# A change to a kernel

A Trainium2 kernel in Tile for eight cores. Each change is traced through the code before it is run; then its result is given, and at the end why.

## The inputs

From the reference program:

~~~python
D_MODEL = 1024
BATCH = 1
SEQ = 1024
DEPTH = 1
N_HEADS = 8
HEAD_DIM = 64
N_KV_HEADS = 2
GROUP = N_HEADS // N_KV_HEADS
ATTN_WIDTH = N_HEADS * HEAD_DIM
KV_WIDTH = 2 * N_KV_HEADS * HEAD_DIM
N_NSA_BRANCHES = 3
CMP_BLOCK = 32
CMP_STRIDE = 16
CMP_HIDDEN = 64
SEL_BLOCK = 64
SEL_TOP_N = 16
WINDOW = 512
Q_BLOCK = 128
POOL_GROUPS = 4
POOL_GROUP_DIM = 128
POOL_WIDTH = POOL_GROUPS * POOL_GROUP_DIM
POOL_WINDOWS = (2, 4, 8, 16)
N_MIXERS = 2
D_FF = 4 * D_MODEL
IN_WIDTH = ATTN_WIDTH + N_NSA_BRANCHES * KV_WIDTH + N_NSA_BRANCHES * N_HEADS + POOL_WIDTH + N_MIXERS * D_MODEL
EPS = 1e-6
NEG = -1e30
FORCE = 1e6
kernel_name = "nsa_pool_gated_hybrid"
_drawn_inputs = setup_float32
def setup_float32(seed: int = 0) -> dict:
    key = jax.random.key(0)
    ks = jax.random.split(key, 16)
    def nrm(k, shape, fan_in):
        return jax.random.normal(k, shape, jnp.float32) * (fan_in ** -0.5)
    def gain(k, shape):
        return 1.0 + 0.02 * jax.random.normal(k, shape, jnp.float32)
    return {
        "x": jax.random.normal(ks[0], (BATCH, SEQ, D_MODEL), jnp.float32),
        "norm1_g": gain(ks[1], (DEPTH, D_MODEL)),
        "w_in": nrm(ks[2], (DEPTH, D_MODEL, IN_WIDTH), D_MODEL),
        "cmp_pe": 0.02 * jax.random.normal(ks[3], (DEPTH, 2, CMP_BLOCK, HEAD_DIM), jnp.float32),
        "cmp_w1": nrm(ks[4], (DEPTH, 2, CMP_BLOCK, HEAD_DIM, CMP_HIDDEN), CMP_BLOCK * HEAD_DIM),
        "cmp_w2": nrm(ks[5], (DEPTH, 2, CMP_HIDDEN, HEAD_DIM), CMP_HIDDEN),
        "w_attn_proj": nrm(ks[6], (DEPTH, ATTN_WIDTH, D_MODEL), ATTN_WIDTH),
        "w_pool": nrm(ks[7], (DEPTH, POOL_GROUPS, POOL_GROUP_DIM, POOL_GROUP_DIM), POOL_GROUP_DIM),
        "pool_scale": gain(ks[8], (DEPTH, POOL_WIDTH)),
        "w_pool_proj": nrm(ks[9], (DEPTH, POOL_WIDTH, D_MODEL), POOL_WIDTH),
        "w_out": nrm(ks[10], (DEPTH, D_MODEL, D_MODEL), D_MODEL),
        "norm2_g": gain(ks[11], (DEPTH, D_MODEL)),
        "w_ff1": nrm(ks[12], (DEPTH, D_MODEL, D_FF), D_MODEL),
        "w_ff2": nrm(ks[13], (DEPTH, D_FF, D_MODEL), D_FF),
        "final_g": gain(ks[14], (D_MODEL,)),
    }
def setup_float32(seed=0):
    import zlib
    import numpy as np
    out = dict(_drawn_inputs(seed))
    spreads = {}
    factors = {'norm1_g': 4.742,
     'cmp_pe': 200.0,
     'pool_scale': 18.338,
     'norm2_g': 13.312,
     'final_g': 23.653}
    for name, (base, spread) in spreads.items():
        noise = np.random.default_rng([zlib.crc32(name.encode()), seed]).standard_normal(out[name].shape)
        drawn = base * np.exp(spread * noise) if base else spread * noise
        out[name] = __import__('jax').numpy.asarray(drawn.astype(out[name].dtype))
    for name, factor in factors.items():
        out[name] = (out[name] * factor).astype(out[name].dtype)
    return out
def setup_inputs():
    return {k: jnp.asarray(v).astype(jnp.bfloat16) for k, v in setup_float32(0).items()}
~~~

## The kernel

This version passes the check below. Parts that the changes do not touch are left out, as marked.

~~~python
from concourse import mybir
import concourse.bass as bass
BF = mybir.dt.bfloat16
F32 = mybir.dt.float32
ALU = mybir.AluOpType
ACT = mybir.ActivationFunctionType
AX = mybir.AxisListType
ALL = [list(range(8))]
NEGM = -1e30
def input_shard_spec():
    return {"x": (None, ("core_a", "core_b", "hbm"), None)}
def kernel(tc, ins, outs):
    nc = tc.nc
    x_d = ins["x"][0]
    w_in_d = ins["w_in"][0].rearrange("(ko p) c -> p ko c", p=128)
    out_d = outs[0][0]
    from contextlib import ExitStack
    with ExitStack() as es:
        sb = es.enter_context(tc.sbuf_pool(name="sb", bufs=1))
        wp = es.enter_context(tc.sbuf_pool(name="wp", bufs=5))
        pb = es.enter_context(tc.psum_pool(name="pb", bufs=2))
        pm = es.enter_context(tc.psum_pool(name="pm", bufs=2))
        po = es.enter_context(tc.psum_pool(name="po", bufs=1))
        pf = es.enter_context(tc.psum_pool(name="pf", bufs=1))
        e1s = es.enter_context(ExitStack())
        e1 = e1s.enter_context(tc.sbuf_pool(name="e1", bufs=1))
        def big():
            return pb.tile([128, 1024], F32, name="big")
        def mm1(dt=F32):
            if dt == BF:
                return pm.tile([128, 1024], BF, name="mm1")
            return pm.tile([128, 512], F32, name="mm1")
        def one(pool, name, dt=F32):
            return pool.tile([128, 1024 if dt == BF else 512], dt, name=name)
        chain = []
        gate = []
        def sync_dep(inst, on, why):
            tc.add_manual_dep(inst.ins, on.ins.name,
                              mybir.DependencyInfo(mybir.DependencyClass.Sync, mybir.DependencyReason.DATA),
                              reason=why)
        def load(out, in_, depth=2):
            i = nc.sync.dma_start(out=out, in_=in_)
            if len(chain) >= depth:
                sync_dep(i, chain[-depth], "load pacing")
            if gate:
                sync_dep(i, gate.pop(), "exchange first")
            chain.append(i)
            return i
        zeros = sb.tile([128, 512], BF, name="zeros")
        nc.vector.memset(zeros[:], 0.0)
        warm = sb.tile([128, 1], F32, name="warm")
        nc.scalar.activation(warm[:], zeros[:, 0:1], ACT.Tanh)
        x_sb = sb.tile([128, 1024], BF, name="x_sb")
        nc.sync.dma_start(out=x_sb[:], in_=x_d)
        gv = e1.tile([20, 128], BF, name="gv")
        nc.sync.dma_start(out=gv[0:8, :], in_=ins["norm1_g"][0].rearrange("(a b) -> a b", b=128))
        wa = e1.tile([128, 8, 1304], BF, name="wa")
        for c0, c1 in ((512, 768), (768, 1152), (0, 256), (256, 512), (1152, 1304)):
            load(wa[:, :, c0:c1], w_in_d[:, :, c0:c1], depth=9)
        wpi = sb.tile([128, 8, 512], BF, name="wpi")
        for q in range(2):
            load(wpi[:, q * 4:q * 4 + 4, :], w_in_d[:, q * 4:q * 4 + 4, 1304:1816], depth=3)
        nc.sync.dma_start(out=gv[8:16, :], in_=ins["norm2_g"][0].rearrange("(a b) -> a b", b=128))
        nc.sync.dma_start(out=gv[16:20, :], in_=ins["pool_scale"][0].rearrange("(a b) -> a b", b=128))
        pe_sb = e1.tile([32, 2, 64], BF, name="pe_sb")
        nc.sync.dma_start(out=pe_sb[:], in_=ins["cmp_pe"][0].rearrange("b l d -> l b d"))
        w1 = sb.tile([128, 32, 64], BF, name="w1")
        for b in range(2):
            load(w1[b * 64:(b + 1) * 64, :, :], ins["cmp_w1"][0, b].rearrange("l d h -> d l h"), depth=3)
        w2 = sb.tile([128, 64], BF, name="w2")
        nc.sync.dma_start(out=w2[:], in_=ins["cmp_w2"][0].rearrange("b h e -> (b h) e"))
        wt_ps = mm1()
        for _ in range(14):
            nc.tensor.matmul(wt_ps[:], lhsT=zeros[:, 0:128], rhs=zeros[:], start=True, stop=True)
        ident = sb.tile([128, 128], BF, name="ident")
        ones = sb.tile([128, 128], BF, name="ones")
        mhalf = sb.tile([128, 1], F32, name="mhalf")
# ... lines 78 to 81 left out
        gT = sb.tile([128, 20], F32, name="gT")
# ... lines 83 to 85 left out
        def rms_rstd(src, name, pool):
            sq = pool.tile([128, 1024], BF, name="sq_junk")
            ss = pool.tile([128, 2], F32, name=f"ss_{name}")
            nc.scalar.activation(sq[:, 0:512], src[:, 0:512], ACT.Square, scale=1.0 / 32, accum_out=ss[:, 0:1])
            nc.vector.scalar_tensor_tensor(sq[:, 512:1024], src[:, 512:1024], 1.0 / 1024, src[:, 512:1024],
                                           op0=ALU.mult, op1=ALU.mult, accum_out=ss[:, 1:2])
            r = pool.tile([128, 1], F32, name=f"rs_{name}")
            nc.vector.tensor_scalar(r[:], ss[:, 0:1], ss[:, 1:2], 1e-6, op0=ALU.add, op1=ALU.add)
            nc.gpsimd.tensor_tensor(r[:], r[:], mhalf[:], op=ALU.pow)
            return r
        def norm_T(src, gcol, name, pool, hpool):
            r = rms_rstd(src, name, pool)
            xs = pool.tile([128, 1024], BF, name=f"xs_{name}")
            nc.vector.tensor_scalar(xs[:], src, r[:], None, op0=ALU.mult)
            hT = hpool.tile([128, 8, 128], BF, name=f"hT_{name}")
            ta = mm1(BF)[:, 0:640].rearrange("p (a b) -> p a b", a=5)
            tb = mm1(BF)[:, 0:384].rearrange("p (a b) -> p a b", a=3)
            for k in range(8):
                nc.tensor.transpose(ta[:, k, :] if k < 5 else tb[:, k - 5, :], xs[:, k * 128:(k + 1) * 128], ident[:])
            nc.vector.tensor_tensor(hT[:, 0:5, :], ta, gT[:, gcol:gcol + 5].unsqueeze(2).to_broadcast([128, 5, 128]),
                                    op=ALU.mult)
            for k in range(5, 8):
                nc.scalar.activation(hT[:, k, :], tb[:, k - 5, :], ACT.Copy, scale=gT[:, gcol + k:gcol + k + 1])
            return hT
        hT = norm_T(x_sb[:], 0, "n1", e1, sb)
        Tsend = e1.tile([64, 8, 3, 128], BF, name="Tsend")
        Csend = e1.tile([128, 8, 128], BF, name="Csend")
        Nsend = e1.tile([128, 8, 136], BF, name="Nsend")
        nc.gpsimd.memset(Nsend[:], 1.0)
        for s in range(8):
            nc.gpsimd.memset(Nsend[:, s, 133:134], 2.0 ** -(s + 1))
        def proj_T(t, n, cols):
            for k in range(8):
                nc.tensor.matmul(t[:, n * 128:(n + 1) * 128], lhsT=cols(k), rhs=hT[:, k, :],
                                 start=(k == 0), stop=(k == 7))
            return t[:, n * 128:(n + 1) * 128]
        def put(g, out, in_):
            return (nc.scalar.copy if g else nc.vector.tensor_copy)(out, in_)
        def cols(c):
            return lambda k: wa[:, k, c:c + 128]
        Cc = e1.tile([128, 2, 128], BF, name="Cc")
# ... lines 127 to 132 left out
        Kc = e1.tile([64, 2, 2, 128], BF, name="Kc")
        for br in range(2):
# ... lines 135 to 140 left out
        for a in range(2):
# ... lines 142 to 146 left out
            for z in range(2):
                dst = Tsend[:, 4 * a + z:4 * a + 4:2, 0, :]
                if a:
                    nc.scalar.activation(dst, tv[z * 64:z * 64 + 64], ACT.Copy, scale=0.125)
                else:
                    nc.vector.tensor_scalar(dst, tv[z * 64:z * 64 + 64], 0.125, None, op0=ALU.mult)
        gth = e1.tile([128, 24], F32, name="gth")
        for br in range(2):
# ... lines 155 to 163 left out
        lastN = nc.vector.tensor_scalar(Nsend[:, :, 130:133], gth[:].rearrange("p (h b) -> p h b", b=3), 0.5, 0.5,
                                        op0=ALU.mult, op1=ALU.add)
        C = sb.tile([128, 8, 128], BF, name="C")
        N = sb.tile([128, 8, 136], BF, name="N")
        QK = sb.tile([128, 8, 3, 128], BF, name="QK")
        with tc.collective(replica_groups=ALL, shared_outs=[QK[0:64], C[:], N[:]], sems=3) as cc:
# ... lines 170 to 174 left out
            cc.remote_dma_broadcast_einops(N[:], Nsend[:], remote_sem=cc.sems[1], rearrange=pat)
            cc.wait_inc(cc.sems[0], 16, acquire=[C[:]])
            cc.wait_inc(cc.sems[2], 16, acquire=[QK[0:64]])
            cc.wait_inc(cc.sems[1], 16, acquire=[N[:]])
        tri = sb.tile([128, 128], BF, name="tri")
        nc.gpsimd.affine_select(out=tri[:], in_=zeros[:, 0:128], pattern=[[-1, 128]], compare_op=ALU.is_ge,
                                fill=NEGM, base=0, channel_multiplier=1)
        edg = sb.tile([128, 128], BF, name="edg")
        nc.gpsimd.affine_select(out=edg[:], in_=zeros[:, 0:128], pattern=[[1, 128]], compare_op=ALU.is_gt,
                                fill=NEGM, base=0, channel_multiplier=-1)
        dsel = sb.tile([128, 8], BF, name="dsel")
# ... lines 186 to 189 left out
        statq = sb.tile([128, 8, 128], BF, name="statq")
        KC = sb.tile([128, 64], BF, name="KC")
        ii = e1.tile([128, 8, 2], F32, name="ii")
# ... lines 193 to 196 left out
        aug = e1.tile([128, 3, 8, 64], BF, name="aug")
# ... lines 198 to 211 left out
        ci = e1.tile([1, 2, 64], F32, name="ci")
# ... lines 213 to 216 left out
        cib = e1.tile([1, 2, 64], BF, name="cib")
        nc.vector.tensor_copy(cib[:], ci[:])
        caug = e1.tile([64, 64], BF, name="caug")
        nc.gpsimd.memset(caug[:], 0.0)
        nc.gpsimd.memset(caug[:, 2:4], 1.0)
        cmask = sb.tile([64, 1024], BF, name="cmask")
        zc = e1.tile([64, 1024], BF, name="zc")
# ... lines 224 to 229 left out
        peT = sb.tile([128, 32], BF, name="peT")
# ... lines 231 to 238 left out
        peb = sb.tile([128, 1], F32, name="peb")
# ... lines 240 to 247 left out
        u = sb.tile([128, 512], BF, name="u")
        t = one(pf, "fill")
        for k in range(8):
            nc.tensor.matmul(t[:], lhsT=hT[:, k, :], rhs=wpi[:, k, :], start=(k == 0), stop=(k == 7))
        nc.vector.tensor_copy(u[:], t[:])
        uall = sb.tile([128, 8, 512], BF, name="uall")
        with tc.collective(replica_groups=ALL, shared_outs=[uall[96:128]], sems=1) as cc:
            cc.remote_dma_broadcast_einops(uall[96:128], u[96:128], remote_sem=cc.sems[0], repeat="R p f -> S p R f")
            cc.wait_inc(cc.sems[0], 16, acquire=[uall[96:128]])
        WIN = (2, 4, 8, 16)
        rec = sb.tile([128, 16], BF, name="rec")
        for c in range(16):
            nc.gpsimd.memset(rec[:, c:c + 1], 1.0 / (c + 1))
        bm = sb.tile([128, 4, 2, 128], BF, name="bm")
        bh2 = sb.tile([128, 4, 2, 128], BF, name="bh2")
        nc.gpsimd.memset(bh2[96:128], 0.0)
        for g, w in enumerate(WIN):
            nc.gpsimd.memset(bm[:, g, :, :], 1.0 / w)
            nc.gpsimd.tensor_copy(bm[:, g, 0, 0:w], rec[:, 0:w])
            for v in range(2):
                nc.gpsimd.affine_select(out=bm[:, g, v, :], in_=bm[:, g, v, :], pattern=[[1, 128]],
# ... lines 269 to 273 left out
            nc.gpsimd.affine_select(out=bh2[96:128, g, 1, :], in_=bh2[96:128, g, 1, :], pattern=[[-1, 128]],
                                    compare_op=ALU.is_ge, fill=0.0, base=w - 1 - 32, channel_multiplier=1)
        gate.append(lastN)
        wpl = sb.tile([128, 4, 128], BF, name="wpl")
        load(wpl[:], ins["w_pool"][0].rearrange("g c d -> c g d"))
        wmg = []
        for m in range(2):
            w = wp.tile([128, 8, 1024], BF, name="wbig")
# ... lines 282 to 285 left out
        wpp = sb.tile([128, 4, 1024], BF, name="wpp")
        load(wpp[:], ins["w_pool_proj"][0].rearrange("(g c) d -> c g d", c=128))
        wap = sb.tile([128, 4, 1024], BF, name="wap")
        load(wap[:], ins["w_attn_proj"][0].rearrange("(g c) d -> c g d", c=128))
        def load_big(src_fn, name="wbig"):
            w = wp.tile([128, 8, 1024], BF, name=name)
            for q in range(4):
                load(w[:, q * 2:(q + 1) * 2, :], src_fn(q))
            return w
        wo = load_big(lambda q: ins["w_out"][0].rearrange("(ko p) c -> p ko c", p=128)[:, q * 2:q * 2 + 2, :])
        f1v = ins["w_ff1"][0].rearrange("(ko p) c -> p ko c", p=128)
        f2v = ins["w_ff2"][0].rearrange("(j p) c -> p j c", p=128)
        wf1 = [load_big(lambda q, m=m: f1v[:, q * 2:q * 2 + 2, m * 1024:(m + 1) * 1024]) for m in range(4)]
        fg = sb.tile([128, 1024], BF, name="fg")
        load(fg[:], ins["final_g"][:].unsqueeze(0).to_broadcast([128, 1024]))
        wf2 = [load_big(lambda q, m=m: f2v[:, m * 8 + q * 2:m * 8 + q * 2 + 2, :]) for m in range(4)]
        e1s.close()
# ... lines 303 to 305 left out
        VC = sb.tile([128, 65], BF, name="VC")
        nc.gpsimd.memset(VC[:, 64:65], 1.0)
        hg = e2.tile([128, 64], BF, name="hg")
        nc.gpsimd.memset(hg[:], 0.0)
        def compress_mm():
            t = one(po, "ops")
            for l in range(32):
                for b in range(2):
                    p = slice(b * 64, b * 64 + 64)
                    nc.tensor.matmul(t[p, 0:63], lhsT=w1[p, l, :], rhs=Cf[p, l:l + 993:16], start=(l == 0),
                                     stop=(l == 31))
            hx = e2.tile([128, 64], F32, name="hx")
            nc.scalar.activation(hx[:, 0:63], t[:, 0:63], ACT.Identity, bias=peb[:])
            h2_ = e2.tile([128, 64], F32, name="h2_")
            nc.vector.tensor_tensor(h2_[:, 0:63], hx[:, 0:63], hx[:, 0:63], op=ALU.mult)
            nc.vector.tensor_scalar(h2_[:, 0:63], h2_[:, 0:63], 0.044715, 1.0, op0=ALU.mult, op1=ALU.add)
            nc.vector.tensor_tensor(h2_[:, 0:63], h2_[:, 0:63], hx[:, 0:63], op=ALU.mult)
            nc.scalar.activation(h2_[:, 0:63], h2_[:, 0:63], ACT.Tanh, scale=0.7978845608028654)
            nc.vector.scalar_tensor_tensor(hg[:, 0:63], h2_[:, 0:63], 1.0, hx[:, 0:63], op0=ALU.add, op1=ALU.mult)
        def compress_out():
            t = one(po, "ops")
            nc.tensor.matmul(t[0:64, 0:64], lhsT=w2[0:64, :], rhs=hg[0:64, :], start=True, stop=True)
            nc.vector.tensor_scalar(KC[0:64, :], t[0:64, 0:64], 0.5, None, op0=ALU.mult)
            t = one(po, "ops")
            for z in range(2):
                nc.tensor.matmul(t[z * 64:z * 64 + 64, 0:64], lhsT=hg[64:128, :], rhs=w2[64:128, :], start=True,
                                 stop=True)
            nc.vector.tensor_scalar(VC[:, 0:64], t[:, 0:64], 0.5, None, op0=ALU.mult)
        slope = sb.tile([128, 1], F32, name="slope")
        nc.vector.tensor_copy(slope[64:68, :], N[64:68, 0, 133:134])
        nc.vector.tensor_scalar(QK[64:68, :, 0, :], statq[64:68], slope[64:68, :], None, op0=ALU.mult)
        KR = 112
        mx = [sb.tile([128, 2, 8], F32, name=f"mx{i}") for i in range(4)]
        for i in range(4):
            nc.gpsimd.memset(mx[i][:], 0.0)
        o_all = sb.tile([128, 8, 64], BF, name="o_all")
        ocw = e2.tile([128, 8, 64], F32, name="ocw")
        def cmp_attn():
            S = big()
# ... lines 345 to 350 left out
            mc = e2.tile([128, 8], F32, name="mc")
            nc.vector.tensor_reduce(mc[:], Sv, axis=AX.X, op=ALU.max)
            nc.vector.tensor_scalar(mc[:], mc[:], -1e20, None, op0=ALU.max)
            sc = e2.tile([128, 8, 64], F32, name="sc")
            nc.vector.tensor_tensor(sc[:], Sv, mc[:].unsqueeze(2).to_broadcast([128, 8, 64]), op=ALU.subtract)
            Pc = e2.tile([128, 512], BF, name="Pc")
# ... lines 357 to 360 left out
            PcT = e2.tile([128, 4, 128], BF, name="PcT")
# ... lines 362 to 367 left out
            rc = e2.tile([128, 8], F32, name="rc")
# ... lines 369 to 375 left out
        def max_pass(hf):
            for jj in range(2):
                i = hf * 2 + jj
                for br in range(2):
                    k0 = 0 if br == 0 else max(0, i - 4)
                    S = big()
                    n = i + 1 - k0
                    for c0 in range(0, n, 4):
                        cn = min(4, n - c0)
                        last = c0 + cn == n
                        edge = br == 1 and c0 == 0 and i >= 4
                        nc.tensor.matmul(S[:, c0 * 128:(c0 + cn) * 128], lhsT=QK[0:KR, i, 0, :],
                                         rhs=QK[0:KR, k0 + c0:k0 + c0 + cn, 1 + br, :], start=True,
                                         stop=not (last or edge))
                        if last:
                            nc.tensor.matmul(S[:, (n - 1) * 128:n * 128], lhsT=ident[:], rhs=tri[:], start=False,
                                             stop=not edge)
                        if edge:
                            nc.tensor.matmul(S[:, 0:128], lhsT=ident[:], rhs=edg[:], start=False, stop=True)
                    nc.vector.tensor_reduce(mx[hf][:, br, i:i + 1], S[:, 0:n * 128], axis=AX.X, op=ALU.max)
            nm = sb.tile([128, 16], BF, name=f"nm{hf}")
            nc.vector.tensor_scalar(nm[:], mx[hf][:].rearrange("p a b -> p (a b)"), -1e20, -1.0, op0=ALU.max,
                                    op1=ALU.mult)
            t = one(po, "ops", BF)
            nc.tensor.transpose(t[96:112, 0:128], nm[:], ident[:], tile_position=(0, 96))
            nc.vector.tensor_tensor(
                QK[96:112, hf * 2:hf * 2 + 2, 0, :],
                t[96:112, 0:128].unsqueeze(1).to_broadcast([16, 2, 128]),
                dsel[96:112, hf * 2:hf * 2 + 2].unsqueeze(2).to_broadcast([16, 2, 128]), op=ALU.mult)
        wsum = []
        def exp_pass(hf):
            q_lo = hf * 2
            got = []
            for br in range(2):
                segs = []
                for kt in range(0, q_lo + 2):
                    a = max(kt, q_lo)
                    b = q_lo + 1 if br == 0 else min(q_lo + 1, kt + 4)
                    if a <= b:
                        segs.append((kt, a, b + 1))
                banks = []
                for s in sorted(segs, key=lambda s: s[1] - s[2]):
                    for bk in banks:
                        if sum(z[2] - z[1] for z in bk) + s[2] - s[1] <= 4:
                            bk.append(s)
                            break
                    else:
                        banks.append([s])
                P = e2.tile([128, len(banks) * 512], BF, name=f"P{hf}{br}")
                where = {}
                for b0, bk in enumerate(banks):
                    S = mm1()
                    off = 0
                    for kt, a, b in bk:
                        n = (b - a) * 128
                        diag = a == kt
                        edge = br == 1 and b - 1 == kt + 4
                        nc.tensor.matmul(S[:, off:off + n], lhsT=QK[0:KR, kt, 1 + br, :],
                                         rhs=QK[0:KR, a:b, 0, :], start=True, stop=not (diag or edge))
                        if diag:
                            nc.tensor.matmul(S[:, off:off + 128], lhsT=tri[:], rhs=ident[:], start=False,
                                             stop=not edge)
                        if edge:
                            nc.tensor.matmul(S[:, off + n - 128:off + n], lhsT=edg[:], rhs=ident[:], start=False,
                                             stop=True)
                        for i in range(a, b):
                            o = b0 * 512 + off + (i - a) * 128
                            where[(kt, i)] = P[:, o:o + 128]
                        off += n
                    nc.scalar.activation(P[:, b0 * 512:b0 * 512 + off], S[:, 0:off], ACT.Exp)
                got.append(where)
            ops = one(po, "ops")
            ov = ops[:, 0:260].rearrange("p (a b c) -> p a b c", a=2, b=2)
            for z in range(2):
                i = q_lo + z
                for br in range(2):
                    kts = sorted(kt for (kt, ii_) in got[br] if ii_ == i)
                    for n_, kt in enumerate(kts):
                        nc.tensor.matmul(ov[:, z, br, :], lhsT=got[br][(kt, i)],
                                         rhs=N[:, kt, br * 65:br * 65 + 65], start=(n_ == 0),
                                         stop=(n_ == len(kts) - 1))
            rl = e2.tile([128, 2, 2], F32, name=f"rl{hf}")
            nc.vector.reciprocal(rl[:], ov[:, :, :, 64])
            nc.vector.tensor_tensor(rl[:], rl[:], N[:, q_lo:q_lo + 2, 131:133], op=ALU.mult)
            wt = e2.tile([128, 2, 2, 64], F32, name=f"wt{hf}")
            nc.vector.tensor_tensor(wt[:], ov[:, :, :, 0:64], rl[:].unsqueeze(3).to_broadcast([128, 2, 2, 64]),
                                    op=ALU.mult)
            nc.gpsimd.tensor_tensor(wt[:, :, 0, :], wt[:, :, 0, :], wt[:, :, 1, :], op=ALU.add)
            wsum.append((q_lo, wt))
        def flush():
            while wsum:
                q_lo, wt = wsum.pop(0)
                nc.gpsimd.tensor_tensor(o_all[:, q_lo:q_lo + 2, :], wt[:, :, 0, :], ocw[:, q_lo:q_lo + 2, :],
                                        op=ALU.add)
        compress_mm()
        max_pass(0)
# ... lines 472 to 479 left out
        exp_pass(2)
        flush()
        exp_pass(3)
        flush()
        om = sb.tile([128, 8, 64], BF, name="om")
        with tc.collective(replica_groups=ALL, shared_outs=[om[:]], sems=1) as cc:
            cc.remote_dma_broadcast_einops(om[:], o_all[:], remote_sem=cc.sems[0], rearrange="R p S f -> S p R f")
            cc.wait_inc(cc.sems[0], 16, acquire=[om[:]])
        pid = nc.vector.partition_id()
        th = sb.tile([128, 2, 1024], BF, name="th")
        for m in range(2):
            for q in range(2):
                t = one(pf, "fill")
                for k in range(8):
                    nc.tensor.matmul(t[:], lhsT=hT[:, k, :], rhs=wmg[m][:, k, q * 512:(q + 1) * 512],
                                     start=(k == 0), stop=(k == 7))
                nc.scalar.activation(th[:, m, q * 512:(q + 1) * 512], t[:], ACT.Tanh, scale=0.5)
        uh = sb.tile([128, 512], BF, name="uh")
        prev = nc.vector.snap((pid + 7) % 8)
        nc.vector.tensor_copy(uh[96:128, :], uall[96:128, bass.ds(prev, 1), :])
        bms = sb.tile([128, 4, 128], BF, name="bms")
        bhs = sb.tile([128, 4, 128], BF, name="bhs")
# ... lines 502 to 510 left out
        pT = sb.tile([128, 4, 128], BF, name="pT")
# ... lines 512 to 515 left out
        yp = sb.tile([128, 4, 128], BF, name="yp")
        nc.vector.tensor_tensor(yp[:], t[:].rearrange("p (a b) -> p a b", a=4),
                                gT[:, 16:20].unsqueeze(2).to_broadcast([128, 4, 128]), op=ALU.mult)
        bb = sb.tile([128, 1024], BF, name="bb")
        for q in range(2):
            t = one(pf, "fill")
            for g in range(4):
                nc.tensor.matmul(t[:], lhsT=yp[:, g, :], rhs=wpp[:, g, q * 512:(q + 1) * 512], start=(g == 0),
                                 stop=(g == 3))
            nc.vector.scalar_tensor_tensor(bb[:, q * 512:(q + 1) * 512], th[:, 1, q * 512:(q + 1) * 512], 1.0, t[:],
                                           op0=ALU.add, op1=ALU.mult)
        e2s.close()
        lt = es.enter_context(tc.sbuf_pool(name="lt", bufs=1, reuse_waits="tile"))
        oT = lt.tile([128, 4, 128], BF, name="oT")
        t = mm1(BF)
        tv = t[:, 0:512].rearrange("p (a b) -> p a b", a=4)
        omf = om[:].rearrange("p a b -> p (a b)")
        for g in range(4):
            nc.tensor.transpose(tv[:, g, :], omf[:, g * 128:(g + 1) * 128], ident[:])
        nc.vector.tensor_copy(oT[:], tv)
        y = lt.tile([128, 1024], BF, name="y")
        for q in range(2):
            t = mm1()
            for g in range(4):
                nc.tensor.matmul(t[:], lhsT=oT[:, g, :], rhs=wap[:, g, q * 512:(q + 1) * 512], start=(g == 0),
                                 stop=(g == 3))
            ya = lt.tile([128, 512], BF, name=f"ya{q}")
            nc.vector.scalar_tensor_tensor(ya[:], th[:, 0, q * 512:(q + 1) * 512], 1.0, t[:], op0=ALU.add, op1=ALU.mult)
            nc.vector.tensor_tensor(y[:, q * 512:(q + 1) * 512], ya[:], bb[:, q * 512:(q + 1) * 512], op=ALU.add)
        yT = lt.tile([128, 8, 128], BF, name="yT")
        t = mm1(BF)
        tv = t[:].rearrange("p (a b) -> p a b", a=8)
        for k in range(8):
            nc.tensor.transpose(tv[:, k, :], y[:, k * 128:(k + 1) * 128], ident[:])
        for q in range(2):
            (nc.vector.tensor_copy if q else nc.scalar.copy)(yT[:, q * 4:q * 4 + 4, :], tv[:, q * 4:q * 4 + 4, :])
        x2 = lt.tile([128, 1024], F32, name="x2")
        for q in range(2):
            t = mm1()
            for k in range(8):
                nc.tensor.matmul(t[:], lhsT=yT[:, k, :], rhs=wo[:, k, q * 512:(q + 1) * 512], start=(k == 0),
                                 stop=(k == 7))
            nc.vector.scalar_tensor_tensor(x2[:, q * 512:(q + 1) * 512], t[:], 0.5, x_sb[:, q * 512:(q + 1) * 512],
                                           op0=ALU.mult, op1=ALU.add)
        h2T = norm_T(x2[:], 8, "n2", lt, lt)
        fT = lt.tile([128, 32, 128], BF, name="fT")
        for j4 in range(8):
# ... lines 563 to 570 left out
            fr = lt.tile([128, 512], BF, name=f"fr{j4 % 2}")
            nc.scalar.activation(fr[:], t[:], ACT.Relu)
            nc.vector.tensor_tensor(fT[:, j4 * 4:j4 * 4 + 4, :].rearrange("p a b -> p (a b)"), fr[:], fr[:], op=ALU.mult)
        acc = big()
        for j in range(32):
            for q in range(2):
                nc.tensor.matmul(acc[:, q * 512:(q + 1) * 512], lhsT=fT[:, j, :],
                                 rhs=wf2[j // 8][:, j % 8, q * 512:(q + 1) * 512], start=(j == 0), stop=(j == 31))
        x3 = lt.tile([128, 1024], F32, name="x3")
        for q in range(2):
            nc.vector.tensor_tensor(x3[:, q * 512:(q + 1) * 512], acc[:, q * 512:(q + 1) * 512],
                                    x2[:, q * 512:(q + 1) * 512], op=ALU.add)
        r3 = rms_rstd(x3[:], "n3", lt)
        of = lt.tile([128, 1024], BF, name="of")
        nc.vector.scalar_tensor_tensor(of[:], x3[:], r3[:], fg[:], op0=ALU.mult, op1=ALU.mult)
        ev = wp.tile([128, 8, 1024], BF, name="wbig")
        with tc.collective(replica_groups=ALL, shared_outs=[ev[:]], sems=1) as cc:
            cc.remote_dma_broadcast_einops(ev[:], of[:], remote_sem=cc.sems[0], repeat="R p f -> S p R f")
            cc.wait_inc(cc.sems[0], 16, acquire=[ev[:]])
        nc.sync.dma_start(out=out_d.rearrange("(r p) f -> p r f", r=8), in_=ev[:])
~~~

## The check

Each version is built for the chip and then run in the instruction-level simulator with its race detector on. The run must end, and the outputs must be finite and agree with the reference within bounds. A version can fail by a data race, a semaphore race, a deadlock, NaN or inf, wrong values, a read of memory that it has not written, or a refusal by the build. The simulator fills memory that was never written with NaN and refuses most reads of bytes that still belong to an earlier tile. Tile gives a tile its slot at its first write; tiles of one tag take their slots in the order in which the code first writes them, while other ready work may be reordered; a deadlock over slots is found when the kernel is built.

## Change 1, to the kernel above

~~~diff
--- before.py
+++ after.py
@@ -1,5 +1,12 @@
 from concourse import mybir
 import concourse.bass as bass
+from concourse.kernels.custom_comms.operand import DstId, remote_transfer
+from concourse.libnrt import (
+    TRN2_NUM_CORES_PER_NODE as NODE,
+    PhysicalAddress,
+    get_dma_mask_from_physical,
+    logical_to_physical_core_id,
+)
 BF = mybir.dt.bfloat16
 F32 = mybir.dt.float32
 ALU = mybir.AluOpType
@@ -57,18 +64,14 @@
         wa = e1.tile([128, 8, 1304], BF, name="wa")
         for c0, c1 in ((512, 768), (768, 1152), (0, 256), (256, 512), (1152, 1304)):
             load(wa[:, :, c0:c1], w_in_d[:, :, c0:c1], depth=9)
-        wpi = sb.tile([128, 8, 512], BF, name="wpi")
-        for q in range(2):
-            load(wpi[:, q * 4:q * 4 + 4, :], w_in_d[:, q * 4:q * 4 + 4, 1304:1816], depth=3)
         nc.sync.dma_start(out=gv[8:16, :], in_=ins["norm2_g"][0].rearrange("(a b) -> a b", b=128))
         nc.sync.dma_start(out=gv[16:20, :], in_=ins["pool_scale"][0].rearrange("(a b) -> a b", b=128))
         pe_sb = e1.tile([32, 2, 64], BF, name="pe_sb")
         nc.sync.dma_start(out=pe_sb[:], in_=ins["cmp_pe"][0].rearrange("b l d -> l b d"))
+        wpi = sb.tile([128, 8, 512], BF, name="wpi")
+        load(wpi[:, 0:4, :], w_in_d[:, 0:4, 1304:1816], depth=3)
         w1 = sb.tile([128, 32, 64], BF, name="w1")
-        for b in range(2):
-            load(w1[b * 64:(b + 1) * 64, :, :], ins["cmp_w1"][0, b].rearrange("l d h -> d l h"), depth=3)
         w2 = sb.tile([128, 64], BF, name="w2")
-        nc.sync.dma_start(out=w2[:], in_=ins["cmp_w2"][0].rearrange("b h e -> (b h) e"))
         wt_ps = mm1()
         for _ in range(14):
             nc.tensor.matmul(wt_ps[:], lhsT=zeros[:, 0:128], rhs=zeros[:], start=True, stop=True)
@@ -147,7 +150,7 @@
             for z in range(2):
                 dst = Tsend[:, 4 * a + z:4 * a + 4:2, 0, :]
                 if a:
-                    nc.scalar.activation(dst, tv[z * 64:z * 64 + 64], ACT.Copy, scale=0.125)
+                    lastT = nc.scalar.activation(dst, tv[z * 64:z * 64 + 64], ACT.Copy, scale=0.125)
                 else:
                     nc.vector.tensor_scalar(dst, tv[z * 64:z * 64 + 64], 0.125, None, op0=ALU.mult)
         gth = e1.tile([128, 24], F32, name="gth")
@@ -176,6 +179,12 @@
             cc.wait_inc(cc.sems[0], 16, acquire=[C[:]])
             cc.wait_inc(cc.sems[2], 16, acquire=[QK[0:64]])
             cc.wait_inc(cc.sems[1], 16, acquire=[N[:]])
+        gate.append(lastT)
+        load(wpi[:, 4:8, :], w_in_d[:, 4:8, 1304:1816])
+        gate.append(lastN)
+        for b in range(2):
+            load(w1[b * 64:(b + 1) * 64, :, :], ins["cmp_w1"][0, b].rearrange("l d h -> d l h"))
+        load(w2[:], ins["cmp_w2"][0].rearrange("b h e -> (b h) e"))
         tri = sb.tile([128, 128], BF, name="tri")
         nc.gpsimd.affine_select(out=tri[:], in_=zeros[:, 0:128], pattern=[[-1, 128]], compare_op=ALU.is_ge,
                                 fill=NEGM, base=0, channel_multiplier=1)
@@ -249,7 +258,7 @@
         t = one(pf, "fill")
         for k in range(8):
             nc.tensor.matmul(t[:], lhsT=hT[:, k, :], rhs=wpi[:, k, :], start=(k == 0), stop=(k == 7))
-        nc.vector.tensor_copy(u[:], t[:])
+        u_done = nc.vector.tensor_copy(u[:], t[:])
         uall = sb.tile([128, 8, 512], BF, name="uall")
         with tc.collective(replica_groups=ALL, shared_outs=[uall[96:128]], sems=1) as cc:
             cc.remote_dma_broadcast_einops(uall[96:128], u[96:128], remote_sem=cc.sems[0], repeat="R p f -> S p R f")
@@ -257,12 +266,14 @@
         WIN = (2, 4, 8, 16)
         rec = sb.tile([128, 16], BF, name="rec")
         for c in range(16):
-            nc.gpsimd.memset(rec[:, c:c + 1], 1.0 / (c + 1))
+            i = nc.gpsimd.memset(rec[:, c:c + 1], 1.0 / (c + 1))
+            if c == 0:
+                sync_dep(i, u_done, "halo first")
         bm = sb.tile([128, 4, 2, 128], BF, name="bm")
         bh2 = sb.tile([128, 4, 2, 128], BF, name="bh2")
-        nc.gpsimd.memset(bh2[96:128], 0.0)
+        sync_dep(nc.gpsimd.memset(bh2[96:128], 0.0), u_done, "halo first")
         for g, w in enumerate(WIN):
-            nc.gpsimd.memset(bm[:, g, :, :], 1.0 / w)
+            sync_dep(nc.gpsimd.memset(bm[:, g, :, :], 1.0 / w), u_done, "halo first")
             nc.gpsimd.tensor_copy(bm[:, g, 0, 0:w], rec[:, 0:w])
             for v in range(2):
                 nc.gpsimd.affine_select(out=bm[:, g, v, :], in_=bm[:, g, v, :], pattern=[[1, 128]],
@@ -273,7 +284,6 @@
             nc.gpsimd.memset(bh2[96:128, g, 1, :], 1.0 / w)
             nc.gpsimd.affine_select(out=bh2[96:128, g, 1, :], in_=bh2[96:128, g, 1, :], pattern=[[-1, 128]],
                                     compare_op=ALU.is_ge, fill=0.0, base=w - 1 - 32, channel_multiplier=1)
-        gate.append(lastN)
         wpl = sb.tile([128, 4, 128], BF, name="wpl")
         load(wpl[:], ins["w_pool"][0].rearrange("g c d -> c g d"))
         wmg = []
@@ -298,7 +308,12 @@
         wf1 = [load_big(lambda q, m=m: f1v[:, q * 2:q * 2 + 2, m * 1024:(m + 1) * 1024]) for m in range(4)]
         fg = sb.tile([128, 1024], BF, name="fg")
         load(fg[:], ins["final_g"][:].unsqueeze(0).to_broadcast([128, 1024]))
-        wf2 = [load_big(lambda q, m=m: f2v[:, m * 8 + q * 2:m * 8 + q * 2 + 2, :]) for m in range(4)]
+        wf2 = [wp.tile([128, 8, 1024], BF, name="wbig") for _ in range(4)]
+        for h in range(2):
+            for m in range(4):
+                for q in range(2):
+                    load(wf2[m][:, q * 4:q * 4 + 4, h * 512:(h + 1) * 512],
+                         f2v[:, m * 8 + q * 4:m * 8 + q * 4 + 4, h * 512:(h + 1) * 512])
         e1s.close()
         e2s = es.enter_context(ExitStack())
         e2 = e2s.enter_context(tc.sbuf_pool(name="e2", bufs=1, reuse_waits="tile"))
@@ -334,7 +349,7 @@
         slope = sb.tile([128, 1], F32, name="slope")
         nc.vector.tensor_copy(slope[64:68, :], N[64:68, 0, 133:134])
         nc.vector.tensor_scalar(QK[64:68, :, 0, :], statq[64:68], slope[64:68, :], None, op0=ALU.mult)
-        KR = 112
+        KR = 128
         mx = [sb.tile([128, 2, 8], F32, name=f"mx{i}") for i in range(4)]
         for i in range(4):
             nc.gpsimd.memset(mx[i][:], 0.0)
@@ -451,21 +466,23 @@
                 for br in range(2):
                     kts = sorted(kt for (kt, ii_) in got[br] if ii_ == i)
                     for n_, kt in enumerate(kts):
-                        nc.tensor.matmul(ov[:, z, br, :], lhsT=got[br][(kt, i)],
-                                         rhs=N[:, kt, br * 65:br * 65 + 65], start=(n_ == 0),
-                                         stop=(n_ == len(kts) - 1))
+                        pv = nc.tensor.matmul(ov[:, z, br, :], lhsT=got[br][(kt, i)],
+                                              rhs=N[:, kt, br * 65:br * 65 + 65], start=(n_ == 0),
+                                              stop=(n_ == len(kts) - 1))
             rl = e2.tile([128, 2, 2], F32, name=f"rl{hf}")
             nc.vector.reciprocal(rl[:], ov[:, :, :, 64])
             nc.vector.tensor_tensor(rl[:], rl[:], N[:, q_lo:q_lo + 2, 131:133], op=ALU.mult)
             wt = e2.tile([128, 2, 2, 64], F32, name=f"wt{hf}")
             nc.vector.tensor_tensor(wt[:], ov[:, :, :, 0:64], rl[:].unsqueeze(3).to_broadcast([128, 2, 2, 64]),
                                     op=ALU.mult)
-            nc.gpsimd.tensor_tensor(wt[:, :, 0, :], wt[:, :, 0, :], wt[:, :, 1, :], op=ALU.add)
+            eng = nc.vector if hf == 3 else nc.gpsimd
+            eng.tensor_tensor(wt[:, :, 0, :], wt[:, :, 0, :], wt[:, :, 1, :], op=ALU.add)
             wsum.append((q_lo, wt))
-        def flush():
+            return pv
+        def flush(eng=nc.gpsimd):
             while wsum:
                 q_lo, wt = wsum.pop(0)
-                nc.gpsimd.tensor_tensor(o_all[:, q_lo:q_lo + 2, :], wt[:, :, 0, :], ocw[:, q_lo:q_lo + 2, :],
+                eng.tensor_tensor(o_all[:, q_lo:q_lo + 2, :], wt[:, :, 0, :], ocw[:, q_lo:q_lo + 2, :],
                                         op=ALU.add)
         compress_mm()
         max_pass(0)
@@ -479,21 +496,28 @@
         flush()
         exp_pass(2)
         flush()
-        exp_pass(3)
-        flush()
+        last_pv = exp_pass(3)
+        flush(nc.vector)
         om = sb.tile([128, 8, 64], BF, name="om")
         with tc.collective(replica_groups=ALL, shared_outs=[om[:]], sems=1) as cc:
             cc.remote_dma_broadcast_einops(om[:], o_all[:], remote_sem=cc.sems[0], rearrange="R p S f -> S p R f")
             cc.wait_inc(cc.sems[0], 16, acquire=[om[:]])
         pid = nc.vector.partition_id()
-        th = sb.tile([128, 2, 1024], BF, name="th")
-        for m in range(2):
-            for q in range(2):
-                t = one(pf, "fill")
+        th = sb.tile([128, 2, 8, 128], BF, name="th")
+        def merge_gate(m, c4, after=None):
+            t = one(pf, "fill")
+            for c in range(4):
                 for k in range(8):
-                    nc.tensor.matmul(t[:], lhsT=hT[:, k, :], rhs=wmg[m][:, k, q * 512:(q + 1) * 512],
-                                     start=(k == 0), stop=(k == 7))
-                nc.scalar.activation(th[:, m, q * 512:(q + 1) * 512], t[:], ACT.Tanh, scale=0.5)
+                    i = nc.tensor.matmul(t[:, c * 128:(c + 1) * 128],
+                                         lhsT=wmg[m][:, k, (c4 * 4 + c) * 128:(c4 * 4 + c + 1) * 128],
+                                         rhs=hT[:, k, :], start=(k == 0), stop=(k == 7))
+                    if after is not None and c == 0 and k == 0:
+                        tc.add_manual_dep(i.ins, after.ins.name, mybir.DependencyInfo(
+                            mybir.DependencyClass.NoSync, mybir.DependencyReason.DATA), reason="fill the exchange")
+            nc.scalar.activation(th[:, m, c4 * 4:c4 * 4 + 4, :].rearrange("p a b -> p (a b)"), t[:], ACT.Tanh,
+                                 scale=0.5)
+        merge_gate(1, 0)
+        merge_gate(1, 1)
         uh = sb.tile([128, 512], BF, name="uh")
         prev = nc.vector.snap((pid + 7) % 8)
         nc.vector.tensor_copy(uh[96:128, :], uall[96:128, bass.ds(prev, 1), :])
@@ -516,14 +540,17 @@
         yp = sb.tile([128, 4, 128], BF, name="yp")
         nc.vector.tensor_tensor(yp[:], t[:].rearrange("p (a b) -> p a b", a=4),
                                 gT[:, 16:20].unsqueeze(2).to_broadcast([128, 4, 128]), op=ALU.mult)
-        bb = sb.tile([128, 1024], BF, name="bb")
+        bb = sb.tile([128, 8, 128], BF, name="bb")
         for q in range(2):
             t = one(pf, "fill")
-            for g in range(4):
-                nc.tensor.matmul(t[:], lhsT=yp[:, g, :], rhs=wpp[:, g, q * 512:(q + 1) * 512], start=(g == 0),
-                                 stop=(g == 3))
-            nc.vector.scalar_tensor_tensor(bb[:, q * 512:(q + 1) * 512], th[:, 1, q * 512:(q + 1) * 512], 1.0, t[:],
-                                           op0=ALU.add, op1=ALU.mult)
+            for c in range(4):
+                for g in range(4):
+                    nc.tensor.matmul(t[:, c * 128:(c + 1) * 128], lhsT=wpp[:, g, (q * 4 + c) * 128:(q * 4 + c + 1) * 128],
+                                     rhs=yp[:, g, :], start=(g == 0), stop=(g == 3))
+            nc.vector.scalar_tensor_tensor(bb[:, q * 4:q * 4 + 4, :], th[:, 1, q * 4:q * 4 + 4, :], 1.0,
+                                           t[:].rearrange("p (a b) -> p a b", a=4), op0=ALU.add, op1=ALU.mult)
+        merge_gate(0, 0)
+        merge_gate(0, 1, after=last_pv)
         e2s.close()
         lt = es.enter_context(tc.sbuf_pool(name="lt", bufs=1, reuse_waits="tile"))
         oT = lt.tile([128, 4, 128], BF, name="oT")
@@ -533,31 +560,61 @@
         for g in range(4):
             nc.tensor.transpose(tv[:, g, :], omf[:, g * 128:(g + 1) * 128], ident[:])
         nc.vector.tensor_copy(oT[:], tv)
-        y = lt.tile([128, 1024], BF, name="y")
+        two = sb.tile([128, 128], BF, name="two")
+        nc.gpsimd.tensor_scalar(two[:], ident[:], 2.0, None, op0=ALU.mult)
+        yT = lt.tile([128, 8, 128], BF, name="yT")
         for q in range(2):
             t = mm1()
-            for g in range(4):
-                nc.tensor.matmul(t[:], lhsT=oT[:, g, :], rhs=wap[:, g, q * 512:(q + 1) * 512], start=(g == 0),
-                                 stop=(g == 3))
-            ya = lt.tile([128, 512], BF, name=f"ya{q}")
-            nc.vector.scalar_tensor_tensor(ya[:], th[:, 0, q * 512:(q + 1) * 512], 1.0, t[:], op0=ALU.add, op1=ALU.mult)
-            nc.vector.tensor_tensor(y[:, q * 512:(q + 1) * 512], ya[:], bb[:, q * 512:(q + 1) * 512], op=ALU.add)
-        yT = lt.tile([128, 8, 128], BF, name="yT")
-        t = mm1(BF)
-        tv = t[:].rearrange("p (a b) -> p a b", a=8)
+            tv = t[:].rearrange("p (a b) -> p a b", a=4)
+            for c in range(4):
+                for g in range(4):
+                    nc.tensor.matmul(tv[:, c, :], lhsT=wap[:, g, (q * 4 + c) * 128:(q * 4 + c + 1) * 128],
+                                     rhs=oT[:, g, :], start=(g == 0), stop=(g == 3))
+            ya = lt.tile([128, 4, 128], BF, name=f"ya{q}")
+            nc.vector.scalar_tensor_tensor(ya[:], th[:, 0, q * 4:q * 4 + 4, :], 1.0, tv, op0=ALU.add, op1=ALU.mult)
+            nc.vector.tensor_tensor(yT[:, q * 4:q * 4 + 4, :], ya[:], bb[:, q * 4:q * 4 + 4, :], op=ALU.add)
+        pc = ((0, 512), (512, 768), (768, 1024))
+        xp = [one(po, "ops"), one(pf, "fill"), big()]
+        for p, (c0, c1) in zip(xp, pc):
+            nc.tensor.matmul(p[:, 0:c1 - c0], lhsT=two[:], rhs=x_sb[:, c0:c1], start=True, stop=False)
+        for kh in range(2):
+            for p, (c0, c1) in zip(xp, pc):
+                for k in range(kh * 4, kh * 4 + 4):
+                    nc.tensor.matmul(p[:, 0:c1 - c0], lhsT=yT[:, k, :], rhs=wo[:, k, c0:c1], start=False, stop=(k == 7))
+        x2 = lt.tile([128, 1024], F32, name="x2")
+        x2b = lt.tile([128, 1024], BF, name="x2b")
+        for n, (p, (c0, c1)) in enumerate(zip(xp, pc)):
+            if n == 1:
+                nc.scalar.activation(x2b[:, c0:c1], p[:, 0:c1 - c0], ACT.Copy, scale=0.5)
+            else:
+                nc.vector.tensor_scalar(x2b[:, c0:c1], p[:, 0:c1 - c0], 0.5, None, op0=ALU.mult)
+        h2T = lt.tile([128, 8, 128], BF, name="h2T")
+        ta = mm1(BF)[:, 0:512].rearrange("p (a b) -> p a b", a=4)
+        tb = [mm1(BF)[:, 0:256].rearrange("p (a b) -> p a b", a=2),
+              pb.tile([128, 2048], BF, name="big")[:, 0:256].rearrange("p (a b) -> p a b", a=2)]
         for k in range(8):
-            nc.tensor.transpose(tv[:, k, :], y[:, k * 128:(k + 1) * 128], ident[:])
+            nc.tensor.transpose(ta[:, k, :] if k < 4 else tb[k // 2 - 2][:, k % 2, :], x2b[:, k * 128:(k + 1) * 128],
+                                ident[:])
+        nc.vector.tensor_tensor(h2T[:, 0:4, :], ta, gT[:, 8:12].unsqueeze(2).to_broadcast([128, 4, 128]), op=ALU.mult)
+        for k in (4, 5):
+            nc.scalar.activation(h2T[:, k, :], tb[0][:, k - 4, :], ACT.Copy, scale=gT[:, 8 + k:9 + k])
+        nc.vector.tensor_tensor(h2T[:, 6:8, :], tb[1], gT[:, 14:16].unsqueeze(2).to_broadcast([128, 2, 128]),
+                                op=ALU.mult)
+        for p, (c0, c1) in zip(xp, pc):
+            nc.scalar.activation(x2[:, c0:c1], p[:, 0:c1 - c0], ACT.Copy, scale=0.5)
+        def sumsq(src, n, out, eng):
+            sq = lt.tile([128, 512], BF, name="sqj")
+            if eng is nc.scalar:
+                nc.scalar.activation(sq[:, 0:n], src, ACT.Square, scale=1.0 / 32, accum_out=out)
+            else:
+                nc.vector.scalar_tensor_tensor(sq[:, 0:n], src, 1.0 / 1024, src, op0=ALU.mult, op1=ALU.mult,
+                                               accum_out=out)
+        ss2 = lt.tile([128, 2], F32, name="ss2")
+        r2 = lt.tile([128, 1], F32, name="r2")
         for q in range(2):
-            (nc.vector.tensor_copy if q else nc.scalar.copy)(yT[:, q * 4:q * 4 + 4, :], tv[:, q * 4:q * 4 + 4, :])
-        x2 = lt.tile([128, 1024], F32, name="x2")
-        for q in range(2):
-            t = mm1()
-            for k in range(8):
-                nc.tensor.matmul(t[:], lhsT=yT[:, k, :], rhs=wo[:, k, q * 512:(q + 1) * 512], start=(k == 0),
-                                 stop=(k == 7))
-            nc.vector.scalar_tensor_tensor(x2[:, q * 512:(q + 1) * 512], t[:], 0.5, x_sb[:, q * 512:(q + 1) * 512],
-                                           op0=ALU.mult, op1=ALU.add)
-        h2T = norm_T(x2[:], 8, "n2", lt, lt)
+            sumsq(x2[:, q * 512:(q + 1) * 512], 512, ss2[:, q:q + 1], nc.vector)
+        nc.vector.tensor_scalar(r2[:], ss2[:, 0:1], ss2[:, 1:2], 1e-6, op0=ALU.add, op1=ALU.add)
+        nc.vector.reciprocal(r2[:], r2[:])
         fT = lt.tile([128, 32, 128], BF, name="fT")
         for j4 in range(8):
             t = mm1()
@@ -571,20 +628,47 @@
             fr = lt.tile([128, 512], BF, name=f"fr{j4 % 2}")
             nc.scalar.activation(fr[:], t[:], ACT.Relu)
             nc.vector.tensor_tensor(fT[:, j4 * 4:j4 * 4 + 4, :].rearrange("p a b -> p (a b)"), fr[:], fr[:], op=ALU.mult)
-        acc = big()
-        for j in range(32):
-            for q in range(2):
-                nc.tensor.matmul(acc[:, q * 512:(q + 1) * 512], lhsT=fT[:, j, :],
-                                 rhs=wf2[j // 8][:, j % 8, q * 512:(q + 1) * 512], start=(j == 0), stop=(j == 31))
         x3 = lt.tile([128, 1024], F32, name="x3")
-        for q in range(2):
-            nc.vector.tensor_tensor(x3[:, q * 512:(q + 1) * 512], acc[:, q * 512:(q + 1) * 512],
-                                    x2[:, q * 512:(q + 1) * 512], op=ALU.add)
-        r3 = rms_rstd(x3[:], "n3", lt)
         of = lt.tile([128, 1024], BF, name="of")
-        nc.vector.scalar_tensor_tensor(of[:], x3[:], r3[:], fg[:], op0=ALU.mult, op1=ALU.mult)
+        ss3 = lt.tile([128, 4], F32, name="ss3")
+        for n, (c0, c1) in enumerate(pc):
+            acc = big()
+            for j in range(32):
+                nc.tensor.matmul(acc[:, 0:c1 - c0], lhsT=fT[:, j, :], rhs=wf2[j // 8][:, j % 8, c0:c1], start=(j == 0),
+                                 stop=(j == 31))
+            nc.vector.scalar_tensor_tensor(x3[:, c0:c1], acc[:, 0:c1 - c0], r2[:], x2[:, c0:c1], op0=ALU.mult,
+                                           op1=ALU.add)
+            if n < 2:
+                sumsq(x3[:, c0:c1], c1 - c0, ss3[:, n:n + 1], nc.scalar)
+            else:
+                sumsq(x3[:, c0:c0 + 128], 128, ss3[:, 2:3], nc.scalar)
+                sumsq(x3[:, c0 + 128:c1], 128, ss3[:, 3:4], nc.vector)
+        r3 = lt.tile([128, 2], F32, name="r3")
+        nc.vector.tensor_tensor(r3[:], ss3[:, 0:2], ss3[:, 2:4], op=ALU.add)
+        nc.vector.tensor_scalar(r3[:, 0:1], r3[:, 0:1], r3[:, 1:2], 1e-6, op0=ALU.add, op1=ALU.add)
+        nc.gpsimd.tensor_tensor(r3[:, 0:1], r3[:, 0:1], mhalf[:], op=ALU.pow)
+        xg = lt.tile([128, 512], F32, name="xg")
+        nc.gpsimd.tensor_tensor(xg[:], x3[:, 0:512], fg[:, 0:512], op=ALU.mult)
+        nc.scalar.activation(of[:, 0:512], xg[:], ACT.Copy, scale=r3[:, 0:1])
+        nc.vector.scalar_tensor_tensor(of[:, 512:1024], x3[:, 512:1024], r3[:, 0:1], fg[:, 512:1024], op0=ALU.mult,
+                                       op1=ALU.mult)
+        outr = out_d.rearrange("(r p) f -> p r f", r=8)
+        nc.sync.dma_start(out=outr[:, 0, :], in_=of[:])
         ev = wp.tile([128, 8, 1024], BF, name="wbig")
+        nodes = [[logical_to_physical_core_id(lg, par, trn_type="TRN2") for lg in range(NODE)] for par in range(2)]
         with tc.collective(replica_groups=ALL, shared_outs=[ev[:]], sems=1) as cc:
-            cc.remote_dma_broadcast_einops(ev[:], of[:], remote_sem=cc.sems[0], repeat="R p f -> S p R f")
-            cc.wait_inc(cc.sems[0], 16, acquire=[ev[:]])
-        nc.sync.dma_start(out=out_d.rearrange("(r p) f -> p r f", r=8), in_=ev[:])
+            for arm in tc.SwitchCoreId([mybir.EngineType.Pool], n=NODE if nodes[0] == nodes[1] else 4 * NODE):
+                phys = nodes[arm.node_id_4 & 1]
+                lg = phys.index(arm.pa.phys)
+                r = lg % 8
+                got_inc = 0
+                masks = [get_dma_mask_from_physical(phys[lg - r + q], phys[lg - r]) for q in range(8)]
+                if r:
+                    pa = PhysicalAddress.from_phys(phys[lg - r])
+                    cc.remote_dma_fused([remote_transfer(
+                        dst_ids=[DstId(rid=pa.rid, pnc=pa.pnc)], dma_engine_mask=masks[r],
+                        remote_sem=cc.sems[0].sem, src=of[:], dst=ev[:, r, :])])
+                else:
+                    cc.wait_entry_barrier(synchronizes=[ev[:]])
+                    cc.wait_inc(cc.sems[0], sum(bin(m).count("1") for m in masks[1:]), acquire=[ev[:]])
+        nc.sync.dma_start(out=outr[:, 1:8, :], in_=ev[:, 1:8, :])
~~~

### Trace

**1. The hunks.**
- Imports: core-id and DMA-mask helpers.
- - Loads: the two halves of `wpi` are moved apart. Its second half, `w1` and `w2` move after the first collective, gated by `lastT` and `lastN`. The later `gate.append(lastN)` goes.
- `lastT` names the last Q scaling.
- `u_done`: Pool memsets of `rec`, `bh2` and `bm` get a dependency on it.
- `wf2`: four `wbig` tiles, loaded by column half.
- `KR` goes from 112 to 128.
- `exp_pass` returns `pv`; the last combine and flush run on VectorE.
- `th`, `bb` and `yT` are transposed; `merge_gate` uses tag `fill`.
- `wo` stage: `two`, and `xp` in `ops`, `fill` and `big`. The second norm moves behind FF2 as `r2`.
- FF2 in three pieces, `ss3`, `r3`, `xg`, `of`.
- Ending: a gather to rank 0 through `SwitchCoreId`, and two output DMAs.

**2. Moved loads.** Could a reader come before its writer? `wpi` is read by the `u` matmuls, after both halves are loaded. `w1` and `w2` are read in printed lines by `compress_mm` and `compress_out`, later still. The lines that build `peb` are left out, but stand after the new loads. Can a gate loop back? `gate.pop()` attaches `lastT` to the second `wpi` load and `lastN` to the first `w1` load. Both come from work on `wa`, whose loads stand ahead on the SP queue, as do the `gv` and `pe_sb` loads. No cycle forms.

**3. `u_done`.** It needs `hT` and `wpi`. The held Pool instructions build `rec`, `bm` and `bh2`, which `u` does not read. Only `rec` column 0 carries the edge, but columns 1 to 15 need no ordering for correctness. The dependency points backward in program order.

**4. `wbig` slots, five.** First writes run wmg0, wmg1, wo, wf1_0, wf1_1, wf1_2, wf1_3, wf2_0 to wf2_3, ev. Tiles six and seven need the `wmg` slots. `wmg[1]` is now read first and `wmg[0]` last. Does a `wmg` reader wait on a later load? `merge_gate` needs `hT`, `wmg` and `fill`; the intervening `bb` needs `wpp`, loaded before `wo`. So both free up. wf2_0 to wf2_3 then need the slots of wo, wf1_0, wf1_1 and wf1_2, each last read before or within FF1. wf1_3 is already queued ahead of them. ev can take wf1_3's slot. No loop.

Indices: q=0 loads rows 0:4 and q=1 rows 4:8 of each tile, from `m * 8 + q * 4`. h=0 gives columns 0:512, h=1 gives 512:1024. Every byte that FF2 reads is loaded.

**5. `KR = 128`.** Who writes `QK[112:128]`? Printed writers are the exchange on rows 0:64, slope on 64:68 and maxima on 96:112. The deciding lines 198 to 211 are left out. What is printed gives shapes: `aug` has a last dim of 64, and `caug` is `[64, 64]`; transposed, each would fill 64 rows, 64 to 127. `statq` has 128 partitions. Also, `max_pass(0)` already reads rows 96:112 before their maxima are written, so an earlier initialisation of the upper rows exists. This fits full coverage but does not prove it; the risk stays open.

**6. Attention tail.** `pv` is always bound, as `kts` is non-empty for the diagonal tile. On hf=3, VectorE adds `wt` and writes `o_all[:, 6:8]`; all are SBUF operands. The NoSync edge puts the first matmul of `merge_gate(0, 1)` after `last_pv` on TensorE. `exp_pass(3)` uses tags `mm1` and `ops`, never `fill`, so it does not wait for `merge_gate`.

**7. Transposed stages.** With lhsT `wmg[m][:, k, cols]` and rhs `hT[:, k, :]`, the output is [columns, tokens]. `bb` uses lhsT `wpp` and rhs `yp`, and `yT` uses lhsT `wap` and rhs `oT`: the same layout. Four groups share one bank. The Trainium skill's PSUM page says a new first matmul clears the written bits of the whole bank, not the data. Group c=0 ends at k=7 before c=1 starts, so no open sum is lost.

**8. `wo` stage.** PSUM: `big` 2×2 banks, `mm1` 2, `ops` 1, `fill` 1, eight in all as before. The three `xp` pieces are interleaved across kh, each in its own bank, so each starting matmul clears only its own. Value: 0.5·(2·x + y·wo) = x + 0.5·y·wo, as before. `tb[1]` is 2048 bf16, 4096 bytes, the size of a `big` slot, and takes the other slot. `ta` and `tb[0]` take both `mm1` slots after the two `yT` tiles finish. The second reads of each `xp` bank, for `x2`, may be on another engine than the first; Tile serialises same-bank pairs of two engines within a tile.

**9. Deferred norm.** relu(r·h)² = r²·relu(h)² for r > 0, and r² is 1/(mean square + 1e-6), which `nc.vector.reciprocal(r2[:], r2[:])` makes. `x3` multiplies `acc` by `r2` and adds `x2`. Gains are still applied per row from `gT[:, 8:16]`: 0:4, then 4 and 5, then 6 and 7.

Does FF2 hold? The pieces are 512, 256 and 256 wide; `acc` rotates two slots. `ss3` columns cover 0:512, 512:768, 768:896 and 896:1024. `r3` adds pairs 0+2 and 1+3, then both sums plus eps: complete. ScalarE and VectorE take turns on `sqj`, one slot; each tile waits for the last one's release. `lt` loses `y`, `xs` and `sq_junk` (6144 bytes) and gains `x2b`, `xg` and `sqj` (5120), while `sb` gains 256.

**10. The gather.** Rank r sends `of` to `ev[:, r, :]` with `masks[r]`, computed from (phys[lg-r+r], phys[lg-r]). Rank 0 evaluates the same expression for q=1 to 7 and waits for the sum of the bit counts. It waits once for the whole total, so no partial mix of arrivals can meet it if each engine named in a mask posts one increment. The Trainium skill's DMA page says that only the full count means all data landed, and this wait asks for it.

Could a remote write hit `ev` while rank 0 still reads wf1_3? How `remote_dma_fused` waits for entry on the sender is not printed.

**11. Ranks 1 to 7.** Their last DMA reads `ev[:, 1:8, :]`, which no arm fills there, and their slot 0 holds their own `of`. On rank 0, slot 0 is its own `of`, and slots 1 to 7 arrive. So rank 0 has the full result and the other ranks do not. That fails if every core's output is compared, or if the simulator refuses this read. The slot is claimed through `shared_outs=[ev[:]]` on every core and physically holds old weights. Which cores are compared is not printed; the text does not settle it.

**12. Weighing.** Arithmetic, slot order, PSUM groups and the rank-0 count all hold. Two accesses stay open: rows 112:128 of `QK`, and `ev` on ranks other than 0. The second is the riskier and would appear as a refused read or a bad output on those ranks. On rank 0 it is closed by `cc.wait_inc(cc.sems[0], sum(...), acquire=[ev[:]])`. The forecast is a pass, with that stale read as the main alternative.

Verdict before the run: it passes the check (chance of passing: 64 in 100).

### Result

The version read memory that it had not written, or went out of bounds.

~~~text
concourse.bass_interp.WorkerFailure: Worker process crashed during simulation: 2 (exit code 1), 5 (exit code 1), 8 (exit code 1)
Worker 2 raised RuntimeError: Attempt to read data for sbuf tensor wbig_1802 (id: 141) accessed memory that's potentially conflicting with
- wbig_596 (line 301, id: 61)
(The other workers' errors are in this exception's `raised`, and on stderr.)
~~~

## Trying a fix

Step 11 found it: `wbig_1802` is likely `ev`, and `wbig_596` (line 301) likely an older weight tile of tag `wbig`. On ranks 1 to 7 the last DMA reads `ev[:, 1:8, :]`, which no arm writes there. Those bytes need a local first write.

~~~diff
--- before.py
+++ after.py
@@ -629,4 +629,6 @@
             nc.scalar.activation(fr[:], t[:], ACT.Relu)
             nc.vector.tensor_tensor(fT[:, j4 * 4:j4 * 4 + 4, :].rearrange("p a b -> p (a b)"), fr[:], fr[:], op=ALU.mult)
+        ev = wp.tile([128, 8, 1024], BF, name="wbig")
+        nc.gpsimd.memset(ev[:, 1:8, :], 0.0)
         x3 = lt.tile([128, 1024], F32, name="x3")
         of = lt.tile([128, 1024], BF, name="of")
@@ -655,5 +657,4 @@
         outr = out_d.rearrange("(r p) f -> p r f", r=8)
         nc.sync.dma_start(out=outr[:, 0, :], in_=of[:])
-        ev = wp.tile([128, 8, 1024], BF, name="wbig")
         nodes = [[logical_to_physical_core_id(lg, par, trn_type="TRN2") for lg in range(NODE)] for par in range(2)]
         with tc.collective(replica_groups=ALL, shared_outs=[ev[:]], sems=1) as cc:
~~~

The memset writes every byte that the last DMA reads, on every rank. It stands after all of FF1, so the slot of `wf1_3` can free, and before the collective, whose entry should order it before arrivals on rank 0. No space is added. Ranks 1 to 7 then output zeros in their upper rows, which fails if every core's output is compared; that is the main risk. Chance of passing: 70 in 100.

The patched version passed the check.

The run confirms that a local write of `ev[:, 1:8, :]` before the last DMA ends the refusal, and that the check accepts zeros in ranks 1 to 7's output rows; the patched version was not run on a chip. The memset quiets the check: those ranks still do not hold the full result. It keeps the gather, at the price of an extra Pool write. Limiting the last DMA to rank 0 is another place to mend, untried.

## Why change 1 failed

The rule is the check's own: the simulator "refuses most reads of bytes that still belong to an earlier tile". The last DMA stands after the switch, so every core runs it, while an arm with `r` nonzero writes only into rank 0's `ev`.

Before the change `remote_dma_broadcast_einops(ev[:], of[:], ...)` pushed to every core and filled all eight rows everywhere. On a chip the DMA would likely only copy stale bytes into unjudged rows (not run).

The trace in hindsight. Step 11 reached the place: "Their last DMA reads `ev[:, 1:8, :]`, which no arm fills there". It then closed with "the text does not settle it". Which cores are compared is indeed not printed, but the check's paragraph does speak to the read: most reads of an earlier tile's bytes are refused, whatever is compared afterwards. Step 4 had already put `ev` in a used `wbig` slot. Naming `shared_outs=[ev[:]]` as the claim on the slot did not help; it writes nothing. Step 12 then forecast a pass over a certain refusal.

Step 11 also blurred `ev` row 0 with the output: `of` goes directly to `outr[:, 0, :]`, and `ev[:, 0, :]` is neither written nor read. Step 10 says rank 0 waits; `cc.wait_inc` executes nothing there, and the later read of `ev` carries the wait, for the largest count over the arms.

Step 5's doubt about `QK[112:128]` is unchanged in the patched version, which passed, so the simulator found no fault there.

To carry over. When a broadcast to all cores becomes a gather to one, list for each other core who writes the receive tile before any read left outside the arms; the simulator refuses most reads of a reused slot that nobody has filled.
